# A change to a kernel

A Trainium2 kernel in raw Bass. Each change is traced through the code before it is run; then its result is given, and at the end why.

## The inputs

From the reference program:

~~~python
D_MODEL = 1024
BATCH = 1
SEQ = 256
DEPTH = 2
GRID_W = 64
CTX_LEN = 256
N_EVEN = (DEPTH + 1) // 2
N_ODD = DEPTH // 2
EPS = 1e-6
GLA_HEADS = 4
GLA_DK = D_MODEL // 16
GLA_DV = D_MODEL // 8
GLA_RANK = 16
GLA_TAU = 16.0
GLA_CHUNK = 64
ML_HEADS = 4
ML_D = D_MODEL // 8
ML_CONV = 3
ML_CHUNK = 64
D_INNER = 2 * D_MODEL
SSD_HEADDIM = 64
SSD_HEADS = D_INNER // SSD_HEADDIM
SSD_GROUPS = 4
SSD_HPG = SSD_HEADS // SSD_GROUPS
SSD_STATE = 128
SSD_CONV = 3
SSD_CHUNK = 128
D_FF = 2816
FFN_CONV = 3
GLA_QK = GLA_HEADS * GLA_DK
GLA_V = GLA_HEADS * GLA_DV
ML_W = ML_HEADS * ML_D
EVEN_SIZES = (GLA_QK, GLA_QK, GLA_V, GLA_V, ML_W, ML_W, ML_W, ML_W, 4 * ML_HEADS)
EVEN_IN = sum(EVEN_SIZES)
SSD_BC = SSD_GROUPS * SSD_STATE
SSD_CONV_CH = D_INNER + 2 * SSD_BC
ODD_SIZES = (D_INNER, SSD_CONV_CH, 2 * SSD_HEADS)
ODD_IN = sum(ODD_SIZES)
DEPTH_2 = 1
HEAD_DIM = 64
BRANCH_WIDTH = D_MODEL // 2
N_BRANCHES = 4
Q_BLOCK = 128
FOX_HEADS = BRANCH_WIDTH // HEAD_DIM
LRU_BLOCKS = 8
def setup_inputs(seed=0):
    out = dict(first_inputs(seed))
    for name, value in second_inputs(seed + 1).items():
        if name != "x":
            out[name + "_2"] = value
    return out
def setup_inputs(seed=0):
    import zlib
    import numpy as np
    out = dict(_drawn_inputs(seed))
    spreads = {}
    factors = {'norm_ffn_g': 2.996,
     'ffn_conv_b': 6.872,
     'gla_ab': 7.436,
     'ml_conv_b': 8.0,
     'gla_norm_g': 7.282,
     'ml_norm_g': 3.371,
     'ssd_conv_b': 6.172,
     'ssd_d': 6.419,
     'ssd_norm_g': 3.463,
     'b_forget_2': 21.368,
     'qn_a_2': 8.0,
     'kn_a_2': 8.0,
     'conv_b_2': 5.325,
     'b_rg_a_2': 180.331,
     'b_rg_x_2': 62.397,
     'qn_c_2': 8.0,
     'kn_c_2': 8.0,
     'cmp_pos_2': 29.034,
     'ln_v_g_2': 7.893,
     'b_spatial_2': 2.904}
    for name, (base, spread) in spreads.items():
        noise = np.random.default_rng([zlib.crc32(name.encode()), seed]).standard_normal(out[name].shape)
        drawn = base * np.exp(spread * noise) if base else spread * noise
        out[name] = jnp.asarray(drawn.astype(out[name].dtype))
    for name, factor in factors.items():
        out[name] = (out[name] * factor).astype(out[name].dtype)
    return out
~~~

## The kernel

This version passes the check below. Parts that the changes do not touch are left out, as marked.

~~~python
from contextlib import ExitStack, contextmanager
import numpy as np
import concourse.bass as bass
from concourse import mybir
F32 = mybir.dt.float32
F32R = mybir.dt.float32r
BF16 = mybir.dt.bfloat16
I32 = mybir.dt.int32
ALU = mybir.AluOpType
ACT = mybir.ActivationFunctionType
AX = mybir.AxisListType
P = 128
D = 1024
KD = D // P
CTX, LAT = 256, 256
T = CTX + LAT
# ... lines 17 to 21 left out
FF = 2816
KF = FF // P
GH, GK, GV = 4, 64, 128
GW = GH * GV
GLEVELS = 7
GTAU = 16.0
MH, MD = 4, 128
# ... lines 29 to 37 left out
BANKS = 8
TPB = 8
RING = 5
PARTS = 3
TOGETHER = 3
# ... lines 43 to 47 left out
FIRST_TILE, N_TILES = {}, {}
_n = 0
for _name, _count in SEGMENTS:
# ... lines 51 to 53 left out
N_BLOCKS = _n // TPB
PRODUCT_BLOCKS = list(range(FIRST_TILE["even_in"] // TPB, N_BLOCKS))
def blocks_of(name):
    first = FIRST_TILE[name] // TPB
    return list(range(first, first + N_TILES[name] // TPB))
def spread_among(few, many):
    out, placed = [], 0
    for i, b in enumerate(many):
        while placed < len(few) * (i + 1) // len(many):
            out.append(few[placed])
            placed += 1
# ... lines 65 to 76 stand in the diff
COLUMNS = [
    ("mod_b0", 48), ("mod_b1", 48), ("mix_g0", 8), ("mix_g1", 8), ("ffn_g0", 8), ("ffn_g1", 8), ("final_g", 8),
# ... lines 79 to 86 left out
for _name, _count in COLUMNS:
# ... lines 88 to 90 left out
class Count:
    def __init__(self, sem):
        self.sem, self.base, self.total = sem, 0, 0
    def up(self, n=1):
        self.total += n
        return self.sem, n
    def at(self, n):
        return self.sem, self.base + n
    def now(self):
        return self.sem, self.total
class Kit:
    def __init__(self, nc, ctx, dram):
# ... lines 103 to 105 left out
        def sb(name, shape, dtype=F32):
            return ctx.enter_context(nc.sbuf_tensor(name, shape, dtype))
        self.ring = sb("weight_ring", [P, RING, TPB * P])
        self.w_hi = sb("weights_high", [P, PARTS, TPB * P], F32R)
        self.w_lo = sb("weights_low", [P, PARTS, TPB * P], F32R)
# ... lines 111 to 119 left out
        self.bank = ctx.enter_context(nc.psum_tensor("banks", [P, BANKS, 512], F32))
        def count(name):
            return Count(ctx.enter_context(nc.semaphore(name)))
# ... lines 123 to 129 stand in the diff
        self.spatial_loaded = count("spatial_loaded")
        self.conds, self.silued = count("conditions_loaded"), count("conditions_ready")
# ... lines 132 to 138 stand in the diff
        self.issued = 0
    def col(self, name, i=0, n=1, rows=slice(0, P)):
# ... lines 141 to 148 left out
    def scope(self):
        with ExitStack() as ctx:
            self.scopes.append(ctx)
            yield
            self.scopes.pop()
# ... lines 154 to 158 left out
    def take(self, *shape, dtype=F32):
        self.n_taken += 1
        t = self.scopes[-1].enter_context(self.nc.sbuf_tensor(f"m{self.n_taken}", [P, int(np.prod(shape))], dtype))
        names = "abcde"[:len(shape)]
        if len(shape) == 1:
            return t[:]
        return t[:].rearrange(f"p ({' '.join(names)}) -> p {' '.join(names)}", **dict(zip(names[1:], shape[1:])))
# ... lines 166 to 182 left out
        self.eng, self.step = eng, step
# ... lines 184 to 187 left out
    link(act.activation(out, total, ACT.Ln, bias=eps, scale=scale))
# ... lines 189 to 198 left out
    def __init__(self, products, empty, on="act", conv=None):
        self.products, self.empty, self.on, self.conv, self.of_posts = products, empty, on, conv, False
# ... lines 201 to 206 left out
def token_products(K, tile, width_h, tokens, width, cols=None):
    n = -(-width // P)
    groups = [[] for _ in tokens]
    for k in range(KD):
        t = tile + k * n
        for i, tok in enumerate(tokens):
            ends = i == len(tokens) - 1 and (t + n) % TPB == 0
# ... lines 214 to 225 stand in the diff
    items = [it for r in rounds for it in r]
    free = {"act": free_act, "dve": free_dve}
    rank, count = [], {"act": 0, "dve": 0}
    for it in items:
# ... lines 230 to 232 left out
    RAW, ACC, LAG, CAST_LAG, LOW_LAG = 4, 8, 3, 5, 5
    finishes = np.cumsum([items[e].conv.finish is not None for e in convs]).tolist()
    posts = np.cumsum([items[e].conv.post is not None for e in convs]).tolist()
# ... lines 236 to 241 stand in the diff
    last_of = [it.products[-1].tile // TPB - first for it in items]
    n_blocks = max(last_of) + 1
# ... lines 244 to 246 left out
    mod_places = [(PLACE[b], b) for b in (mods[1] if mods else [])]
    begun = len(K.parts_ready)
    n_known = part0 + n_blocks
# ... lines 250 to 252 left out
    due = np.maximum.accumulate([min(n_known, part0 + b + PARTS) for b in last_of]).tolist()
    due[-1] = n_known
# ... lines 255 to 266 stand in the diff
    K.last_place = last_place
    if mods:
        mods[0].plan(mods[1])
    with nc.Block() as block:
        @block.tensor
        def _(pe):
            e, seen, posts_seen = 0, -1, False
            for r in rounds:
                for j in range(len(r)):
                    if e + j >= banks:
                        q = e + j - banks
                        pe.wait_ge(*free[items[q].on].at(rank[q]))
                for k in range(len(r[0].products)):
                    for j, it in enumerate(r):
                        p = it.products[k]
                        if prepare and j == 0 and e * len(it.products) + k < prepare.n:
                            pe.wait_ge(*prepare.ready.at(e * len(it.products) + k + 1))
# ... lines 284 to 286 left out
                        if b > seen:
                            seen = b
                            pe.wait_ge(*K.parts_ready[part0 + b])
# ... lines 290 to 307 left out
                e += len(r)
        @block.sync
# ... lines 310 to 317 stand in the diff
            wait_loaded(K, act, place)
# ... lines 319 to 330 stand in the diff
                c = items[convs[i]].conv
                if c.finish is None:
                    return
                act.wait_ge(*tapped.at(i + 1))
                c.finish(act, acc[:, i % ACC, 0:c.n]).then_inc(*finished.up())
            def cast_high(i):
# ... lines 337 to 340 left out
                c.post.high(act, acc[:, i % ACC, 0:c.n]).then_inc(*cast.up())
            if prepare:
                prepare.scalar_first(act)
            for g in range(begun, n_ahead):
                high_part(act, g)
# ... lines 346 to 356 stand in the diff
                    n_high += 1
                if it.on != "act":
                    while n_finish < n_conv:
                        finish(n_finish)
                        n_finish += 1
                    while n_cast < n_conv:
                        cast_high(n_cast)
                        n_cast += 1
                    if beside:
                        beside.scalar(act, e, free_dve.at(rank[e]))
                    continue
                act.wait_ge(K.done.sem, done0 + e + 1)
                bank = K.bank[:, e % banks, :]
                if not it.conv:
                    it.empty(act, bank).then_inc(*free_act.up())
# ... lines 372 to 375 left out
                if i >= RAW:
                    act.wait_ge(*tapped.at(i - RAW + 1))
# ... lines 378 to 385 left out
                act.activation(raw[:, i % RAW, 0:c.n], bank[:, 0:c.n], ACT.Copy).then_inc(*free_act.up())
# ... lines 387 to 398 left out
        def _(dve):
# ... lines 400 to 432 left out
            def flush():
                nonlocal n_post, n_rest
                while n_post < i:
                    post(n_post)
                    n_post += 1
                while n_rest < i:
# ... lines 439 to 458 stand in the diff
                if it.conv:
                    group.append(i)
# ... lines 461 to 467 left out
            if mods:
                while mod_places:
                    mods[0].block(dve, *mod_places.pop(0))
# ... lines 471 to 488 stand in the diff
            self.K.release[PLACE[b]] = (self.K.mod_done.sem, self.planned)
    def load(self, sync):
        for c in range(2):
            sync.dma_start(self.cond[:, c, :], self.K.dram["cond"][c].partition_broadcast(P)).then_inc(*self.K.conds.up(16))
# ... lines 493 to 508 stand in the diff
        dve.wait_ge(*K.mod_done.now())
        first = FIRST_TILE["mod0"] // TPB
        for layer in range(2):
            js = [b - first - 48 * layer for b in blocks if (b - first) // 48 == layer]
            if js:
                m = K.mod[:, layer, js[0]:js[-1] + 1, :]
                dve.tensor_tensor(m, m, last(K.col(f"mod_b{layer}", js[0], len(js)), 2), ALU.add)
# ... lines 516 to 544 left out
        def empty(dve, link, bank, n=n):
# ... lines 546 to 556 left out
class Normalise:
    def __init__(self, K, t0, gain, shift_scale=None, rows=None):
        self.rows = rows
        self.K, self.t0, self.gain, self.shift_scale, self.n = K, t0, gain, shift_scale, KD
    def take(self, rows):
        K, self.width = self.K, T - self.t0
        *self.place, self.rstd, amp = (self.rows or rows)[:KD + 2]
        self.amp = amp[:, 0:2 * KD].rearrange("p (w k) -> p w k", k=KD)
        self.rooted, self.scaled, self.normed, self.whole, self.high, self.ready, self.scalar_step = K.counts(7)
        self.parts = [K.h_parts(self.width, k) for k in range(KD)]
    def scalar_first(self, act):
        K = self.K
        rsqrt(act, Link(act, self.scalar_step), self.rstd, K.sum_squares(self.t0), K.small[:, 0:1],
              1.0 / D).then_inc(*self.rooted.up())
    def scalar(self, act):
        K, t0 = self.K, self.t0
        def high_part(k):
            act.wait_ge(*(self.whole if self.shift_scale else self.normed).at(k + 1))
            act.activation(self.parts[k][0], self.place[k], ACT.Copy).then_inc(*self.high.up())
# ... lines 576 to 579 left out
        layer, shift, _scale = self.shift_scale
        act.wait_ge(*self.scaled.at(1))
        for k in range(KD):
            act.wait_ge(*self.normed.at(k + 1))
            for a, b, which in REGIONS:
                if a >= t0:
                    part = self.place[k][:, a - t0:b - t0]
# ... lines 587 to 592 left out
    def vector(self, dve):
        K, t0 = self.K, self.t0
        if self.shift_scale:
            layer, _shift, scale = self.shift_scale
# ... lines 597 to 611 left out
        for k in range(KD):
# ... lines 613 to 616 left out
            dve.tensor_tensor(lo, self.place[k], hi.bitcast(F32), ALU.subtract).then_inc(*self.ready.up())
# ... lines 618 to 639 stand in the diff
            self.square(act, item - 1, self.before)
        self.before = emptied
        if item == KD - 1:
            self.square(act, item, emptied)
    def vector(self, dve, item, emptied):
        k = item - self.first - 1
        if 1 <= k < KD - 2:
# ... lines 647 to 653 stand in the diff
        pe.wait_ge(*self.added.at(KD - 3))
# ... lines 655 to 661 stand in the diff
        pass
class Split:
    LEAD = 3
    def __init__(self, K, pairs, make=None):
        self.K, self.pairs, self.make, self.n = K, pairs, make, len(pairs)
    def take(self, rows):
        self.made, self.high, self.ready = self.K.counts(3)
# ... lines 669 to 675 left out
    def vector(self, dve):
# ... lines 677 to 681 left out
        for i, (whole, hi, lo) in enumerate(self.pairs):
            make(i + self.LEAD)
            dve.wait_ge(*self.high.at(i + 1))
            dve.tensor_tensor(lo, whole, hi.bitcast(F32), ALU.subtract).then_inc(*self.ready.up())
# ... lines 686 to 758 left out
class Gate:
# ... lines 760 to 765 left out
    def low(self, dve, g):
        return dve.tensor_tensor(self.lo, g, self.hi.bitcast(F32), ALU.subtract)
def feed_forward(K, layer, t0, mods=None):
    n = T - t0
    with K.scope():
        gated_hi, gated_lo = K.take(KF, n, dtype=F32R), K.take(KF, n, dtype=F32R)
        with K.activations(KD * n):
            rounds = []
            first = FIRST_TILE[f"up{layer}"]
            for j in range(KF):
                for half in range(2):
                    c = half * KF + j
                    def finish(act, acc):
                        return act.activation(acc, acc, ACT.Silu)
                    conv = Conv(n, K.col(f"conv_w{layer}", 4 * 44 + c), K.col(f"conv_b{layer}", c),
                                conv_taps_ffn(lambda tap, c=c: K.col(f"conv_w{layer}", tap * 44 + c), t0 == 0),
                                finish if half else None, Gate(gated_hi[:, j, :], gated_lo[:, j, :]) if half else None)
# ... lines 783 to 800 stand in the diff
        R = MlstmGates.R
        parts, gcol, ecol = K.take(T, dtype=F32R), K.take(TT, R), K.take(TT, R)
# ... lines 803 to 809 left out
    with K.activations(KD * T):
        parts = Split(K, [(f[name][:, j, :], *K.h_parts(T, base + j))
                          for name, base in (("gg", 0), ("mq", 4)) for j in range(4)])
        run_products(K, first_together(residual_items(K, "even_out", KD, lambda k: K.h_parts(T, k), 0,
                                                      lambda m, which: K.mod[:, 0, 16 + m, which:which + 1])), prepare=parts,
                     beside=SumSquares(K, 0), banks=BANKS - 1)
# ... lines 816 to 822 left out
def even_projection(K, f, modulator):
    first = FIRST_TILE["even_in"]
    rounds, tile = [], first
# ... lines 826 to 849 left out
        rounds.append([Item(g, empty(i)) for i, g in enumerate(groups)])
        tile += 4 * KD
    for dest, m, bias in ((f["low"], 48, None), (f["li"], 36, "ml_li_b"), (f["lf"], 36, "ml_lf_b")):
        def empty(act, bank, dest=dest, m=m, bias=bias):
            if bias is None:
                return act.activation(dest[0:m, :], bank[0:m, :], ACT.Copy)
# ... lines 856 to 862 stand in the diff
    ready, logged, vector_step, scalar_step, pool_step = K.counts(5)
    e = K.take(4, T)
    z = la
    with nc.Block() as block:
# ... lines 867 to 880 left out
        def _(pe):
            for d in range(2):
                for pair in range(2):
                    r = slice(32 * d, 32 * d + 16)
                    pe.matmul(K.bank[:, 2 * d + pair, :], a2[r, pair * P:pair * P + P], f["low"][r, :],
                              start=True, stop=True).then_inc(*ready.up())
# ... lines 887 to 1029 left out
    turned, kept, summed, updated = K.counts(4)
# ... lines 1031 to 1070 left out
    made, squared, rooted, scaled, turned, gated, vector_step = K.counts(7)
    on = spare.rearrange("p i a t -> p (i a t)").rearrange("p (c v) -> p c v", v=GW)
# ... lines 1073 to 1131 left out
        self.K, self.parts, self.gcol, self.ecol = K, parts, gcol, ecol
# ... lines 1133 to 1136 left out
        self.step_a, self.step_v, self.logged, self.cleared, self.ems, self.floored, self.turned = K.counts(7)
# ... lines 1138 to 1141 left out
        link, e = Link(act, self.step_a), self.e
        link(act.activation(e, self.lf, ACT.Abs))
        link(act.activation(e, e, ACT.Exp, scale=-1.0))
# ... lines 1145 to 1152 left out
        link = Link(dve, self.step_v)
# ... lines 1154 to 1159 left out
        link = Link(dve, self.step_v)
# ... lines 1161 to 1179 left out
def mlstm(K, f, parts, gcol, ecol):
# ... lines 1181 to 1187 left out
    raised, scored, kept, eased, exped, weighted, made, unit_done, picks, vector_step = K.counts(10)
    PEAK, QK, OUT = (0, 7), 1, (3, 5)
    UNITS = 2 * MH
    with nc.Block() as block:
# ... lines 1192 to 1233 left out
        def _(dve):
# ... lines 1235 to 1248 left out
            def divide(u):
# ... lines 1250 to 1259 left out
                for t in range(TT):
                    o = K.bank[:, OUT[u % 2] + t // 2, (t % 2) * 256:(t % 2) * 256 + MD]
                    acc = hacc[:, t, h * MD:h * MD + MD]
# ... lines 1263 to 1315 left out
    gatedh, squared, rooted, scaled, turned, vector_step = K.counts(6)
    squares = W[:, 0:2, :, :].rearrange("p u s t -> p (u s t)").rearrange("p (i v) -> p i v", v=MD)
    ss, rt = K.take(TT, MH), K.take(TT, MH)
    with nc.Block() as block:
        @block.vector
        def _(dve):
# ... lines 1322 to 1328 left out
            for c in range(TT):
                dve.wait_ge(*turned.at(c + 1))
# ... lines 1331 to 1344 left out
        def _(pe):
            for c in range(TT):
                pe.wait_ge(*scaled.at(c + 1))
                for h in range(MH):
                    mm = pe.transpose(K.bank[:, c, h * P:h * P + P], hacc[:, c, h * MD:h * MD + MD], K.ident[:])
                mm.then_inc(*turned.up())
    K.stage_end()
def log1p_small(link, dve, e, t, w, w2):
    link(dve.tensor_scalar(t, e, 2.0, None, ALU.add))
    link(dve.reciprocal(t, t))
    link(dve.tensor_tensor(w, e, t, ALU.mult))
    link(dve.tensor_tensor(w2, w, w, ALU.mult))
    link(dve.tensor_scalar(t, w2, 1.0 / 17.0, None, ALU.mult))
    for n in (15, 13, 11, 9, 7, 5, 3):
# ... lines 1359 to 1371 stand in the diff
            back_x = K.take(LT, SI)
            wx = xc.rearrange("p a t -> p (a t)").rearrange("p (c x) -> p c x", c=2)
            ssd_context(K, wx, xt, back_x, bs, dcol, state)
            cb = xt[:, 0:2, :].rearrange("p c x -> p (c x)")[:, 0:2 * SG * 3 * P]
            spare = (bs.rearrange("p c g n -> p (c g n)"), xt[:, 0:2, :].rearrange("p c x -> p (c x)")[:, 2 * SG * 3 * P:])
            cb = cb.rearrange("p (d g b t) -> p d g b t", d=2, g=SG, b=3)
            with K.scope():
                ssd_latent(K, xl, xt[:, LT:TT, :], back_x, bt, ct, cb, state, cum, dcol, spare, xc)
            normed = ssd_combine(K, xl, zs, xc)
        with K.activations(KI * LAT):
            parts = Split(K, [(xl[:, c, :], *K.h_parts(LAT, c)) for c in range(KI)], normed)
# ... lines 1383 to 1389 stand in the diff
        n = T if c < 20 else LAT
        def finish(act, acc, c=c):
            if c < 16:
                act.activation(xc[:, c, :], acc[:, 0:CTX], ACT.Silu)
                return act.activation(xl[:, c, :], acc[:, CTX:T], ACT.Silu)
            return act.activation(bt[:, c - 16, :] if c < 20 else ct[:, c - 20, :], acc, ACT.Silu)
        conv = Conv(n, K.col("ssd_conv_w", 24 + c), K.col("ssd_conv_b", c),
                    conv_taps_1d(lambda tap, c=c: K.col("ssd_conv_w", tap * 24 + c), n // 256), finish)
        rounds.append([Item(tile_products(tile, KD, lambda k, n=n: K.h_parts(T, k, T - n, T), n), None, "act", conv)])
        tile += KD
    rounds.append([Item(tile_products(tile, KD, lambda k: K.h_parts(T, k), T),
                        lambda act, bank: act.activation(dt, bank[0:64, :], ACT.Identity,
                                                         bias=K.col("ssd_dt_b", rows=slice(0, 64)), scale=1.0))])
    tile += KD
    for c in range(KI):
# ... lines 1405 to 1414 stand in the diff
        self.wend, self.acol = K.take(CTX)[self.R, :], K.take(2)[self.R, :]
        self.step_a, self.step_v, self.exped, self.summed, self.decayed, self.ready, self.turned = K.counts(7)
    def scalar(self, act, item, emptied):
        K, e = self.K, self.e
        link = Link(act, self.step_a)
        if item == self.FIRST:
# ... lines 1421 to 1423 left out
            act.activation(e, e, ACT.Exp, scale=-1.0).then_inc(*self.exped.up())
        if item == self.SECOND:
            act.wait_ge(*self.summed.at(1))
            act.activation(self.wend, self.wend, ACT.Exp, scale=-1.0).then_inc(*self.decayed.up())
    def sync(self, sync):
        pass
    def gpsimd(self, pool):
        pass
    def vector(self, dve, item, emptied):
        if item != self.LAST:
            return
        e, w, la, dt, cum, wend = self.e, self.w, self.la, self.dt, self.cum, self.wend
        link = Link(dve, self.step_v)
        dve.wait_ge(*self.exped.at(1))
        log1p_small(link, dve, e, self.t, w, self.w2)
        link(dve.scalar_tensor_tensor(dt, dt, 0.0, e, ALU.max, ALU.add))
        link(dve.tensor_scalar(la, dt, self.acol[:, 0:1], -1.0, ALU.mult, ALU.mult))
        one = w
        link(dve.memset(one, 1.0))
        for a, b in ((0, CTX), (CTX, T)):
            link(dve.tensor_tensor_scan(cum[0:32, a:b], one[0:32, a:b], la[0:32, a:b], 0.0, ALU.mult, ALU.add))
            link(dve.tensor_tensor_scan(cum[32:64, a:b][:, ::-1], one[32:64, a:b], la[32:64, a:b][:, ::-1], 0.0,
                                        ALU.mult, ALU.add))
        dve.tensor_scalar(wend[0:32, :], cum[0:32, 0:CTX], cum[0:32, CTX - 1:CTX], None, ALU.subtract)
        dve.tensor_scalar(wend[32:64, :], cum[32:64, 0:CTX], cum[32:64, 0:1], None, ALU.subtract).then_inc(*self.summed.up())
        dve.wait_ge(*self.decayed.at(1))
        dve.tensor_tensor(wend, wend, dt[:, 0:CTX], ALU.mult).then_inc(*self.ready.up())
        dve.wait_ge(*self.turned.at(1))
        dve.tensor_copy(self.dcol.rearrange("p i h -> p (i h)"), self.K.bank[:, BANKS - 1, 0:6 * 64])
    def tensor(self, pe, item):
        if item != self.LAST:
            return
        pe.wait_ge(*self.ready.at(1))
# ... lines 1457 to 1460 left out
        mm.then_inc(*self.turned.up())
WEND, DT, CUM = 0, 2, 4
def ssd_turn(K, xc, xl, bt, xt, bs):
    nc = K.nc
    turned, kept = K.counts(2)
# ... lines 1466 to 1472 left out
    with nc.Block() as block:
        @block.tensor
        def _(pe):
            for j, (src, _d) in enumerate(jobs):
                if j >= BANKS:
                    pe.wait_ge(*kept.at(j - BANKS + 1))
# ... lines 1479 to 1487 left out
def ssd_context(K, wx, xt, xb, bs, dcol, state):
    nc = K.nc
    weighted, summed, vector_step = K.counts(3)
# ... lines 1491 to 1553 left out
    raised, opened, bounded, exped, weighted, entered, used, added, prepared, vector_step = K.counts(10)
# ... lines 1555 to 1650 left out
    gated, squared, summed, scalar_step = K.counts(4)
# ... lines 1652 to 1697 left out
        self.K = K
        self.rg, self.spatial, self.spatial_b, self.ln = K.take(2, KB, P), K.take(8, P), K.take(P), K.take(BW)
    def load(self, sync):
        K = self.K
        sync.dma_start(self.rg, K.dram["rg_w"]).then_inc(*K.rg_loaded.up(16))
        sync.dma_start(self.spatial, K.dram["spatial_w"]).then_inc(*K.spatial_loaded.up(16))
        sync.dma_start(self.spatial_b[0:8, :], K.dram["spatial_b"]).then_inc(*K.spatial_loaded.up(16))
        sync.dma_start(self.ln, K.dram["ln_v_g"].partition_broadcast(P)).then_inc(*K.spatial_loaded.up(16))
class Pass:
    def __init__(self, q, k, v, row_bias, gate, o, add):
        self.q, self.k, self.v, self.row_bias, self.gate, self.o, self.add = q, k, v, row_bias, gate, o, add
# ... lines 1709 to 1723 left out
    first = FIRST_TILE["in2"]
    rounds, tile = [], first
# ... lines 1726 to 1730 left out
        rounds.append([Item(g, lambda act, bank, i=i: act.activation(f[name][:, i, :], bank[:, 0:width], func))
                       for i, g in enumerate(groups)])
# ... lines 1733 to 1753 left out
    run_products(K, first_together(rounds), prepare=Normalise(K, CTX, "norm2", None, spare), beside=SparseSteps(K, f, n_before, **buffers), banks=4)
NEG = 1e30
SIDE = 3
def attention(K, passes, addmask, beside):
# ... lines 1758 to 1765 left out
    scored, masked, negated, exped, turned, kept, used, emptied, vector_step = K.counts(9)
    SCORE, TURN, OUT, N_SCORE, AHEAD = 0, 4, 6, SIDE, 3
# ... lines 1768 to 1865 left out
    (turned,) = K.counts(1)
# ... lines 1867 to 1891 left out
        self.K, self.f, self.begin, self.o, self.addmask = K, f, begin, o, addmask
        S = self.SLOT
        self.sq, self.rt = f["mg"][:, 28:32, :], f["mg"][:, 24:28, :]
        self.head_ones = K.take(P)
        self.w1, self.w2 = K.take(2, CB // 2, P), K.take(2, P)
# ... lines 1897 to 1904 left out
        self.e, self.one = K.take(LAT)[0:8, :], K.take(LAT)[0:8, :]
# ... lines 1906 to 1911 left out
        K = self.K
# ... lines 1913 to 1915 left out
        link = Link(pool, self.pool_step)
# ... lines 1917 to 1931 left out
        K, f, S, u = self.K, self.f, self.SLOT, item - self.begin
# ... lines 1933 to 1996 left out
        K, f, u = self.K, self.f, item - self.begin
# ... lines 1998 to 2051 left out
        K, f = self.K, self.f
# ... lines 2053 to 2062 left out
        K, f, S, u = self.K, self.f, self.SLOT, item - self.begin
        link = Link(dve, self.vector_step)
# ... lines 2065 to 2132 left out
        self.K, self.f, self.side = K, f, side
        self.xc, self.r, self.ig, self.a, self.m = (K.take(KB, LAT) for _ in range(5))
# ... lines 2135 to 2140 left out
        K, f = self.K, self.f
# ... lines 2142 to 2167 left out
        K, f = self.K, self.f
        link = Link(act, self.scalar_step)
# ... lines 2170 to 2196 left out
        K, f = self.K, self.f
        link = Link(dve, self.vector_step)
        xc, r, ig, a, m, sp = self.xc, self.r, self.ig, self.a, self.m, self.sp
# ... lines 2200 to 2254 left out
def merge(K, f, out):
    nc = K.nc
    branches = ("ga", "gb", "gc", "gd")
    with K.activations(4 * KB * LAT):
        parts = Split(K, [(f[name][:, j, :], *K.h_parts(LAT, 4 * b + j))
                          for b, name in enumerate(branches) for j in range(KB)])
        tmp, total = K.take(LAT), K.take(LAT)
        merged_hi, merged_lo = K.take(KD, LAT, dtype=F32R), K.take(KD, LAT, dtype=F32R)
        first = FIRST_TILE["branch2"]
        rounds = []
# ... lines 2265 to 2278 left out
        run_products(K, rounds, prepare=parts)
        run_products(K, residual_items(K, "out2", KD, lambda k: (merged_hi[:, k, :], merged_lo[:, k, :]), CTX, None))
    (stored,) = K.counts(1)
    with nc.Block() as block:
        @block.sync
        def _(sync):
            sync.dma_start(out, K.x[:, :, CTX:T]).then_inc(*stored.up(16))
            sync.wait_ge(*stored.at(16))
    K.stage_end()
# ... lines 2288 to 2304 stand in the diff
    return a.reshape(-1, P).T
# ... lines 2306 to 2320 left out
        up = v["ffn_w_up"][l]
# ... lines 2322 to 2330 left out
    parts["even_in"] = [feature_tiles(x) for x in (gq, gk, gg, mq, mk)] + [token_tiles(x) for x in (gv, mv, mo)] + \
                       [feature_tiles(small.reshape(D, 3 * P))]
    parts["even_out"] = [feature_tiles(v["even_w_out"][0])]
# ... lines 2334 to 2336 left out
    parts["ssd_in"] = [feature_tiles(w[:, SI:SI + 3072]), feature_tiles(widened(w[:, SI + 3072:])), feature_tiles(w[:, 0:SI])]
    parts["ssd_out"] = [feature_tiles(v["ssd_w_out"][0])]
# ... lines 2339 to 2352 left out
    parts["out2"] = [feature_tiles(v["w_out_2"][0])]
# ... lines 2354 to 2394 left out
    w2 = np.stack([np.tile(v[n][0], (1, 2)) for n in ("cmp_k_w2_2", "cmp_v_w2_2")], axis=1)
# ... lines 2396 to 2423 left out
~~~

## The check

Each version is built for the chip and then run in the instruction-level simulator with its race detector on. The run must end, and the outputs must be finite and agree with the reference within bounds. A version can fail by a data race, a semaphore race, a deadlock, NaN or inf, wrong values, a read of memory that it has not written, or a refusal by the build. The simulator fills memory that was never written with NaN and refuses most reads of bytes that still belong to an earlier tile.

## Change 1, to the kernel above

~~~diff
--- before.py
+++ after.py
@@ -65,12 +65,12 @@
         out.append(b)
     return out
 MOD_FIRST = 16
-MOD_EVEN = 16
-STREAM = blocks_of("mod0")[:MOD_FIRST] \
-    + blocks_of("even_in")[:TOGETHER] \
-    + spread_among(blocks_of("mod0")[MOD_FIRST:] + blocks_of("mod1")[:MOD_EVEN], blocks_of("even_in")[TOGETHER:]) \
-    + blocks_of("even_out") + blocks_of("up0") + spread_among(blocks_of("mod1")[MOD_EVEN:], blocks_of("down0"))
-for _name in ("ssd_in", "ssd_out", "up1", "down1", "in2", "branch2", "out2"):
+MOD_DOWN = 28
+STREAM = blocks_of("mod0")[:MOD_FIRST] + blocks_of("even_in")[:TOGETHER] \
+    + spread_among(blocks_of("mod0")[MOD_FIRST:], blocks_of("even_in")[TOGETHER:]) \
+    + blocks_of("even_out") + blocks_of("up0") + spread_among(blocks_of("mod1")[:MOD_DOWN], blocks_of("down0")) \
+    + blocks_of("ssd_in")[:TOGETHER] + spread_among(blocks_of("mod1")[MOD_DOWN:], blocks_of("ssd_in")[TOGETHER:])
+for _name in ("ssd_out", "up1", "down1", "in2", "branch2", "out2"):
     STREAM += blocks_of(_name)
 PLACE = {b: i for i, b in enumerate(STREAM)}
 assert sorted(STREAM) == list(range(N_BLOCKS))
@@ -123,7 +123,7 @@
         self.loaded = [count(f"weights_loaded{i}") for i in range(RING)]
         self.mod_done = count("modulation_steps")
         self.high_done = count("weights_high_done")
-        self.low_done = {"dve": count("weights_low_done_dve"), "pool": count("weights_low_done_pool")}
+        self.low_done = count("weights_low_done")
         self.used = count("weights_used")
         self.done = count("products_done")
         self.cmp_loaded, self.rg_loaded = count("compression_loaded"), count("recurrence_loaded")
@@ -132,7 +132,6 @@
         self.release = {}
         self.parts_ready = []
         self.parts_used = []
-        self.low_by = []
         self.n_product_blocks, self.last_place = 0, MOD_FIRST
         self.pool = [count(f"stage_signal{i}") for i in range(48)]
         self.free = list(self.pool)
@@ -214,12 +213,12 @@
             groups[i].append(Product(lambda o: o[:, 0:width], t, K.h_parts(width_h, k, tok * P, tok * P + P),
                                      k == 0, k == KD - 1, ends, width / P, True))
     return groups
-def run_products(K, rounds, low_on="dve", mods=None, prepare=None, beside=None, banks=BANKS, on_dve=None):
+def run_products(K, rounds, mods=None, prepare=None, beside=None, banks=BANKS):
     with K.scope():
-        _run_products(K, rounds, low_on, mods, prepare, beside, banks, on_dve)
+        _run_products(K, rounds, mods, prepare, beside, banks)
 def first_together(rounds, n=TOGETHER):
     return [[it for r in rounds[:n] for it in r]] + rounds[n:]
-def _run_products(K, rounds, low_on, mods, prepare, beside, banks, on_dve):
+def _run_products(K, rounds, mods, prepare, beside, banks):
     nc = K.nc
     free_act, free_dve, tapped, finished, multiplied, cast, posted, vector_step = K.counts(8)
     w_hi, w_lo = K.w_hi, K.w_lo
@@ -236,6 +235,8 @@
     if convs:
         n = max(items[e].conv.n for e in convs)
         raw, acc = K.take(RAW, n), K.take(ACC, n)
+        if beside:
+            beside.borrow([raw[:, i, :] for i in range(RAW)])
     done0 = K.done.total
     first = items[0].products[0].tile // TPB
     part0 = K.n_product_blocks
@@ -255,12 +256,9 @@
     if prepare:
         prepare.take([a[:, i, :] for a, m in ((acc, ACC), (raw, RAW)) for i in range(m)] if convs else None)
     for g in range(begun, n_known):
-        by = "dve" if on_dve and g >= part0 and on_dve(g - part0) else low_on
-        low = K.low_done[by]
-        low.total += 1
-        K.low_by.append(by)
-        K.parts_ready.append(low.now())
-        K.release[PLACE[PRODUCT_BLOCKS[g]]] = low.now()
+        K.low_done.up()
+        K.parts_ready.append(K.low_done.now())
+        K.release[PLACE[PRODUCT_BLOCKS[g]]] = K.low_done.now()
     n_ahead = begun
     while prepare and n_ahead < min(n_known, part0 + PARTS) and PLACE[PRODUCT_BLOCKS[n_ahead]] < K.last_place + RING:
         n_ahead += 1
@@ -310,8 +308,6 @@
         def _(sync):
             if beside:
                 beside.sync(sync)
-            if mods and not mods[0].loaded:
-                mods[0].load(sync)
             load_weights(K, sync, last_place)
         def high_part(act, g):
             place = PLACE[PRODUCT_BLOCKS[g]]
@@ -319,12 +315,10 @@
             if g >= PARTS:
                 act.wait_ge(*K.parts_used[g - PARTS])
             act.activation(w_hi[:, g % PARTS, :], K.ring[:, place % RING, :], ACT.Copy).then_inc(*K.high_done.up())
-        def low_part(eng, g, by):
-            if K.low_by[g] != by:
-                return
-            eng.wait_ge(K.high_done.sem, g + 1)
-            eng.tensor_tensor(w_lo[:, g % PARTS, :], K.ring[:, PLACE[PRODUCT_BLOCKS[g]] % RING, :],
-                              w_hi[:, g % PARTS, :].bitcast(F32), ALU.subtract).then_inc(K.low_done[by].sem, 1)
+        def low_part(dve, g):
+            dve.wait_ge(K.high_done.sem, g + 1)
+            dve.tensor_tensor(w_lo[:, g % PARTS, :], K.ring[:, PLACE[PRODUCT_BLOCKS[g]] % RING, :],
+                              w_hi[:, g % PARTS, :].bitcast(F32), ALU.subtract).then_inc(K.low_done.sem, 1)
         @block.scalar
         def _(act):
             def finish(i):
@@ -346,11 +340,6 @@
             if prepare:
                 prepare.scalar(act)
             n_conv, n_finish, n_cast, n_high = 0, 0, 0, n_ahead
-            if mods and not mods[0].loaded:
-                while n_high < min(n_known, part0 + 2):
-                    high_part(act, n_high)
-                    n_high += 1
-                mods[0].silu(act)
             for e, it in enumerate(items):
                 while n_high < due[e]:
                     high_part(act, n_high)
@@ -439,20 +428,21 @@
                     rest(n_rest)
                     n_rest += 1
             for g in range(begun, n_ahead):
-                low_part(dve, g, "dve")
+                low_part(dve, g)
             if prepare:
                 prepare.vector(dve)
             link = Link(dve, vector_step)
             i, n_low, n_post, n_rest = 0, n_ahead, 0, 0
             group = []
             for e, it in enumerate(items):
+                if it.on == "dve":
+                    flush()
                 while mod_places and mod_places[0][0] < PLACE[PRODUCT_BLOCKS[min(due[e], part0 + n_blocks) - 1]]:
                     mods[0].block(dve, *mod_places.pop(0))
                 while n_low < due[e]:
-                    low_part(dve, n_low, "dve")
+                    low_part(dve, n_low)
                     n_low += 1
                 if it.on == "dve":
-                    flush()
                     dve.wait_ge(K.done.sem, done0 + e + 1)
                     it.empty(dve, link, K.bank[:, e % banks, :]).then_inc(*free_dve.up())
                     dve.wait_ge(*free_dve.now())
@@ -471,18 +461,14 @@
                 mods[0].end(dve, mods[1])
         @block.gpsimd
         def _(pool):
-            for g in range(begun, n_ahead):
-                low_part(pool, g, "pool")
             if beside:
                 beside.gpsimd(pool)
-            for g in range(n_ahead, n_known):
-                low_part(pool, g, "pool")
     K.stage_end()
 class Modulator:
     def __init__(self, K, cond):
         self.K, self.cond = K, cond
-        self.unread = K.take(2, D, dtype=BF16)
-        self.planned, self.loaded = K.mod_done.total, False
+        self.unread = K.take(D, dtype=BF16)
+        self.planned = K.mod_done.total
     def plan(self, blocks):
         for b in blocks:
             self.planned += 2
@@ -493,16 +479,15 @@
     def silu(self, act):
         act.wait_ge(*self.K.conds.now())
         act.activation(self.cond, self.cond, ACT.Silu).then_inc(*self.K.silued.up())
-        self.loaded = True
     def block(self, dve, place, b):
         K = self.K
         dve.wait_ge(*K.silued.now())
         layer, j = divmod(b - FIRST_TILE["mod0"] // TPB, 48)
         wait_loaded(K, dve, place)
         for c in range(2):
-            if K.mod_done.total >= 2:
-                dve.wait_ge(K.mod_done.sem, K.mod_done.total - 1)
-            dve.scalar_tensor_tensor(self.unread[:, c, :], K.ring[:, place % RING, :], 1.0, self.cond[:, c, :],
+            if K.mod_done.total:
+                dve.wait_ge(*K.mod_done.now())
+            dve.scalar_tensor_tensor(self.unread, K.ring[:, place % RING, :], 1.0, self.cond[:, c, :],
                                      ALU.mult, ALU.mult, accum_out=K.mod[:, layer, j, c:c + 1]).then_inc(*K.mod_done.up())
     def end(self, dve, blocks):
         K = self.K
@@ -618,22 +603,25 @@
 class SumSquares:
     def __init__(self, K, t0, beside=True, first=0):
         self.first = first
-        self.K, self.t0, self.sq = K, t0, K.take(2, T - t0)
+        self.K, self.t0, self.beside = K, t0, beside
         self.squared, self.added, self.summed = K.counts(3)
-        self.beside, self.acc = beside, K.take(T - t0) if beside else None
+        if not first:
+            self.borrow([K.take(T - t0) for _ in range(3 if beside else 2)])
+    def borrow(self, rows):
+        self.sq, self.acc = rows[0:2], rows[-1]
     def square(self, act, k, made):
         act.wait_ge(*made)
         if self.beside and k >= 3:
             act.wait_ge(*self.added.at(k - 2))
         if not self.beside and k >= 2:
             act.wait_ge(*self.summed.at(k - 1))
-        out = self.acc if self.beside and k == 0 else self.sq[:, k % 2, :]
+        out = self.acc if self.beside and k == 0 else self.sq[k % 2]
         act.activation(out, self.K.x[:, k, self.t0:T], ACT.Square).then_inc(*self.squared.up())
     def total(self, pe, squares, start, stop):
         return pe.matmul(self.K.sum_squares(self.t0), self.K.ones[:], squares, start=start, stop=stop)
     def add(self, pe, k):
         pe.wait_ge(*self.squared.at(k + 1))
-        self.total(pe, self.sq[:, k % 2, :], k == 0, k == KD - 1).then_inc(*self.summed.up())
+        self.total(pe, self.sq[k % 2], k == 0, k == KD - 1).then_inc(*self.summed.up())
     def scalar(self, act, item, emptied):
         item -= self.first
         if item:
@@ -647,7 +635,7 @@
             dve.wait_ge(*self.squared.at(k + 1))
             if k >= 2:
                 dve.wait_ge(*self.added.at(k - 1))
-            dve.tensor_tensor(self.acc, self.acc, self.sq[:, k % 2, :], ALU.add).then_inc(*self.added.up())
+            dve.tensor_tensor(self.acc, self.acc, self.sq[k % 2], ALU.add).then_inc(*self.added.up())
     def tensor(self, pe, item):
         if item - self.first != KD - 1:
             return
@@ -655,7 +643,7 @@
         self.total(pe, self.acc, True, False)
         for k in (KD - 2, KD - 1):
             pe.wait_ge(*self.squared.at(k + 1))
-            self.total(pe, self.sq[:, k % 2, :], False, k == KD - 1)
+            self.total(pe, self.sq[k % 2], False, k == KD - 1)
     def sync(self, sync):
         pass
     def gpsimd(self, pool):
@@ -783,18 +771,10 @@
                     rounds.append([Item(tile_products(first + (2 * j + half) * KD, KD, lambda k: K.h_parts(n, k), n), None, "act", conv)])
             down = residual_items(K, f"down{layer}", KF, lambda k: (gated_hi[:, k, :], gated_lo[:, k, :]), t0,
                                   lambda m, which: K.mod[:, layer, 40 + m, which:which + 1])
-            prepare = Normalise(K, t0, f"ffn_g{layer}", (layer, 24, 32))
-            if not mods:
-                for r in down:
-                    r[0].of_posts = True
-                run_products(K, first_together(rounds) + down, "pool", prepare=prepare,
-                             beside=SumSquares(K, t0, first=len(rounds)), banks=BANKS - 1,
-                             on_dve=lambda b: b >= 2 * KF or b % 4 == 3)
-                return
-            run_products(K, first_together(rounds), "pool", prepare=prepare)
-        with K.scope():
-            modulator = Modulator(K, K.take(2, D))
-            run_products(K, down, "pool", (modulator, mods), beside=SumSquares(K, t0), banks=BANKS - 1)
+            for r in down:
+                r[0].of_posts = True
+            run_products(K, first_together(rounds) + down, mods, Normalise(K, t0, f"ffn_g{layer}", (layer, 24, 32)),
+                         SumSquares(K, t0, first=len(rounds)), BANKS - 1)
 def even_mixer(K, cond_top, a2):
     f, cum = cond_top
     with K.scope():
@@ -856,7 +836,7 @@
             return act.activation(dest[0:m, :], bank[0:m, :], ACT.Identity, bias=K.col(bias, rows=slice(0, m)), scale=1.0)
         rounds.append([Item(tile_products(tile, KD, h, T), empty)])
         tile += KD
-    run_products(K, first_together(rounds), "pool", (modulator, blocks_of("mod0")[MOD_FIRST:] + blocks_of("mod1")[:MOD_EVEN]),
+    run_products(K, first_together(rounds), (modulator, blocks_of("mod0")[MOD_FIRST:]),
                  Normalise(K, 0, "mix_g0", (0, 0, 8)))
 def gla_decays(K, f, a2, la, masks):
     nc = K.nc
@@ -1359,13 +1339,13 @@
         link(dve.scalar_tensor_tensor(t, t, 1.0 / n, w2, ALU.add, ALU.mult))
     link(dve.scalar_tensor_tensor(t, t, 1.0, w, ALU.add, ALU.mult))
     link(dve.tensor_scalar(e, t, 2.0, None, ALU.mult))
-def odd_mixer(K):
+def odd_mixer(K, mods):
     with K.scope():
         zs, xl, xc = K.take(KI, LAT), K.take(KI, LAT), K.take(KI, CTX)
         bt, ct, dt = K.take(SG, T), K.take(SG, LAT), K.take(T)[0:64, :]
         cum, dcol = K.take(T)[0:64, :], K.take(6, 64)
         with K.activations(KD * T):
-            ssd_projection(K, zs, xl, xc, bt, ct, dt, cum, dcol)
+            ssd_projection(K, zs, xl, xc, bt, ct, dt, cum, dcol, mods)
         with K.scope():
             xt, bs, state = K.take(TT, SI), K.take(LT, SG, SN), K.take(2, SI)
             ssd_turn(K, xc, xl, bt, xt, bs)
@@ -1383,7 +1363,7 @@
             run_products(K, residual_items(K, "ssd_out", KI, lambda k: K.h_parts(LAT, k), CTX,
                                            lambda m, which: K.mod[:, 1, 16 + m, which:which + 1]), prepare=parts,
                          beside=SumSquares(K, CTX), banks=BANKS - 1)
-def ssd_projection(K, zs, xl, xc, bt, ct, dt, cum, dcol):
+def ssd_projection(K, zs, xl, xc, bt, ct, dt, cum, dcol, mods):
     first = FIRST_TILE["ssd_in"]
     rounds, tile = [], first
     for c in range(24):
@@ -1405,10 +1385,12 @@
         rounds.append([Item(tile_products(tile, KD, lambda k: K.h_parts(T, k, CTX, T), LAT),
                             lambda act, bank, c=c: act.activation(zs[:, c, :], bank[:, 0:LAT], ACT.Silu))])
         tile += KD
-    run_products(K, first_together(rounds), "pool", prepare=Normalise(K, 0, "mix_g1", (1, 0, 8)), beside=SsdSteps(K, dt, cum, dcol),
+    run_products(K, first_together(rounds), mods, prepare=Normalise(K, 0, "mix_g1", (1, 0, 8)), beside=SsdSteps(K, dt, cum, dcol),
                  banks=BANKS - 1)
 class SsdSteps:
     FIRST, SECOND, LAST = 25, 36, 40
+    def borrow(self, rows):
+        pass
     def __init__(self, K, dt, cum, dcol):
         self.K, self.dt, self.cum, self.dcol, self.R = K, dt, cum, dcol, slice(0, 64)
         self.e, self.t, self.w, self.w2, self.la = (K.take(T)[self.R, :] for _ in range(5))
@@ -2288,17 +2270,17 @@
 def build(nc, dram, out):
     with ExitStack() as ctx:
         K = Kit(nc, ctx, dram)
+        modulator = Modulator(K, K.take(2, D))
         with K.scope():
             features = even_features(K)
             a2 = K.take(256)
             with K.activations(KD * T):
-                modulator = Modulator(K, K.take(2, D))
                 with K.scope():
                     setup(K, modulator, features[0], a2)
                 even_projection(K, features[0], modulator)
             even_mixer(K, features, a2)
-        feed_forward(K, 0, 0, blocks_of("mod1")[MOD_EVEN:])
-        odd_mixer(K)
+        feed_forward(K, 0, 0, (modulator, blocks_of("mod1")[:MOD_DOWN]))
+        odd_mixer(K, (modulator, blocks_of("mod1")[MOD_DOWN:]))
         feed_forward(K, 1, CTX)
         hybrid_layer(K, out)
 def feature_columns(a):
~~~

### Trace

1. The hunks, in order.
   - STREAM: even_in now carries only `mod0[16:]`. `mod1` is spread over down0 (28 blocks) and ssd_in (20). PLACE changes with it.
   - `low_done` becomes one semaphore, and `low_by` goes.
   - `run_products` loses `low_on` and `on_dve`.
   - `beside.borrow` hands over the rows of `raw`.
   - The planning loop counts `low_done` for every part.
   - Sync loses `mods[0].load`, and scalar loses `mods[0].silu`.
   - `low_part` runs on Vector only. GpSimd keeps `beside.gpsimd` alone.
   - `flush()` moves ahead of the modulation and low parts.
   - `unread` shrinks from [2, D] to [D], and each step waits for the one before.
   - SumSquares uses `sq` and `acc` from lent rows or its own takes.
   - `feed_forward` makes one call for both layers.
   - The odd mixer takes `mods`; SsdSteps gets an empty `borrow`.
   - The modulator is taken at the top of `build`.

2. Names and arguments. Does every `beside` with convolutions have `borrow`? SumSquares and SsdSteps do. SparseSteps is not shown with one, but its call passes `spare` as the rows of Normalise, which is needed when `take` receives None, the case without convs. `borrow` is then not called. In `feed_forward` the positions are rounds, mods, prepare, beside, banks, matching the new signature.

3. Lent rows. SumSquares takes raw slots 0, 1 and 3 while convolutions 40 to 43 may still use them. Its first item is 44. Before a non-act item the scalar queue runs `finish` for all remaining convs; conv 43 has half = 1, so it waits `tapped.at(44)` before `beside.scalar`. Normalise's use of raw[0] and raw[1] for `rstd` and `amp` comes at the start of the stage. The widths are 512 and 512 in layer 0, 256 and 256 in layer 1. The rows are free when written.

4. `unread`. With one buffer, step c waits `mod_done.now()`, the full count of all earlier steps, before it overwrites. The Trainium skill warns that a Vector instruction's drain does not make data visible to the next; this wait covers it. `planned` starts from `mod_done.total` at construction and rises by 2 a block, and one object now serves all stages, so release values stay cumulative. `silu` and `load` leave `run_products`; `silued` is a lasting count, and `setup(K, modulator, ...)` took the first modulator through both before, as the removed `loaded` flag kept the first product stage from repeating it. `cond` now lives on. Nothing is lost here.

5. Space in feed-forward 0. Gated parts are 2·22·512·4 = 90112 bytes, activations 2·8·512·4 = 32768 if both parts are whole, raw and acc 12·2048 = 24576, ring 20480, weight parts 24576, x 16384: 208896 before small tensors. The kept modulator adds 8192 + 2048 = 10240, giving 219136. Columns, masks and others are partly left out, so the total cannot be closed against 229376. It remains a possible build refusal, not a shown one.

6. The low parts' move to Vector. GpSimd used to do them in the even projection (`run_products(..., "pool", ...)`), independently of Vector's modulation blocks. Now both are in one Vector stream, in this order per item:
   `while mod_places and mod_places[0][0] < PLACE[...due[e]...]: mods[0].block(...)`
   and only then `while n_low < due[e]: low_part(dve, n_low)`.
   Can a modulation block need a ring slot that a later low part of the same item must free? Release of a product block's place is `K.low_done.now()`, so its low part is what frees the slot; RING is 5.

7. First trips of even_in, part0 = 0. Feature tiles are 2+2+4+4+4 = 16 blocks, one item each, so `last_of` is 0, 1, ..., 15 and due rises one block per item: 3, 4, ..., 18. One new block at a time has one or two modulation blocks just ahead of it. A modulation block at place p needs place p − 5, which is an earlier product block (low part already issued) or an earlier modulation block. These trips move.

8. The middle trip: the first token group (gv). `token_products` has n = 4 and t = tile + 4k, k to 7, so each item spans 32 tiles, 4 blocks. `last_of` goes from 15 (item 15) to 19 (item 16), so due goes from 18 to 22: blocks 18 to 21 become due at once.
   Places: 16 + 3 lead, then 32 modulation blocks spread over 31 − 3 = 28 blocks. Block b has i = b − 3 and place 19 + i + 32(i+1)//28.
   - block 17: 19 + 14 + 17 = 50
   - block 18: 19 + 15 + 18 = 52
   - block 19: 19 + 16 + 19 = 54
   - block 20: 19 + 17 + 20 = 56
   - block 21: 19 + 18 + 21 = 58
   Modulation blocks sit at 51, 53, 55 and 57, all below PLACE of block 21, so Vector runs all four before any low part of this item.

9. The wait at place 57. `wait_loaded(K, dve, 57)` needs the load of slot 57 % 5 = 2, which holds place 52, block 18. That load must wait for `release[52]`, the count after low part 18. Low parts 0 to 17 have been issued; 18 comes after the modulation loop on the very queue that is waiting. The body of `load_weights` is left out, but `K.release` is filled for this purpose, and a load without it would overwrite block 18 unread.
   Could another engine free it? GpSimd no longer runs `low_part`, and scalar's high part 18 only raises `high_done`. `flush()` does not run low parts. Vector waits for the load, the load for Vector: a cycle whatever the timing.

10. Other stages. In down0 an item is 22 tiles, so due jumps by two or three blocks with about 1.27 modulation blocks to each; the same order applies, but this comes after the stall. Moving `flush()` ahead at item 44 is itself sound: due[43] = 46 has blocks 44 and 45 already split, so the tensor queue can use them and scalar can go on to its casts.

11. Forecast. The space total is possible but unproven. The cycle at item 16 of the even projection is met on every schedule: Vector waits for place 57 while the low part that frees place 52 stands behind it. The expected failure is a deadlock.

Verdict before the run: it deadlocks (chance of passing: 10 in 100).

### Result

The version deadlocked.

~~~text
DeadlockException: Deadlock detected!
simulate(): machine quiescent with 40 timeline(s) still parked — deadlock:
  core 0 I-1165: parked on SemWait { wait: SyncWait { sync_type: semaphore, id: 107, ant_name: Some("weights_low_done"), wait_mode: sem_ge_imm, wait_value: Some(19), wait_reg: None }, receive_overhead_ns: 0 }
  core 0 I-1379: parked on SemWait { wait: SyncWait { sync_type: semaphore, id: 103, ant_name: Some("weights_loaded3"), wait_mode: sem_ge_imm, wait_value: Some(192), wait_reg: None }, receive_overhead_ns: 4 }
  core 0 I-1668: parked on SemWait { wait: SyncWait { sync_type: semaphore, id: 102, ant_name: Some("weights_loaded2"), wait_mode: sem_ge_imm, wait_value: Some(192), wait_reg: None }, receive_overhead_ns: 11 }
  core 0 I-1788: parked on SemWait { wait: SyncWait { sync_type: semaphore, id: 96, ant_name: Some("barrier_Pool_Activation_PE_DVE_SP_gather"), wait_mode: sem_ge_imm, wait_value: Some(4), wait_reg: None }, receive_overhead_ns: 8 }
  core 0 I-755: parked on SemWait { wait: SyncWait { sync_type: semaphore, id: 107, ant_name: Some("weights_low_done"), wait_mode: sem_ge_imm, wait_value: Some(19), wait_reg: None }, receive_overhead_ns: 29 }
[cut]
~~~

## Trying a fix

Step 9 found this: weights_low_done stands short of 19, low part 18, while a timeline waits for weights_loaded2 at 192. Vector must take modulation and low parts in place order. Two more waits share the fault: `flush()` before item 44's low parts, and SsdSteps' sums at LAST.

~~~diff
--- before.py
+++ after.py
@@ -436,12 +436,11 @@
             group = []
             for e, it in enumerate(items):
-                if it.on == "dve":
-                    flush()
-                while mod_places and mod_places[0][0] < PLACE[PRODUCT_BLOCKS[min(due[e], part0 + n_blocks) - 1]]:
-                    mods[0].block(dve, *mod_places.pop(0))
                 while n_low < due[e]:
+                    while mod_places and mod_places[0][0] < PLACE[PRODUCT_BLOCKS[n_low]]:
+                        mods[0].block(dve, *mod_places.pop(0))
                     low_part(dve, n_low)
                     n_low += 1
                 if it.on == "dve":
+                    flush()
                     dve.wait_ge(K.done.sem, done0 + e + 1)
                     it.empty(dve, link, K.bank[:, e % banks, :]).then_inc(*free_dve.up())
@@ -1413,5 +1412,7 @@
         pass
     def vector(self, dve, item, emptied):
-        if item != self.LAST:
+        if item == self.LAST:
+            self.weigh(dve)
+        if item != self.SECOND:
             return
         e, w, la, dt, cum, wend = self.e, self.w, self.la, self.dt, self.cum, self.wend
@@ -1429,6 +1430,7 @@
         dve.tensor_scalar(wend[0:32, :], cum[0:32, 0:CTX], cum[0:32, CTX - 1:CTX], None, ALU.subtract)
         dve.tensor_scalar(wend[32:64, :], cum[32:64, 0:CTX], cum[32:64, 0:1], None, ALU.subtract).then_inc(*self.summed.up())
+    def weigh(self, dve):
         dve.wait_ge(*self.decayed.at(1))
-        dve.tensor_tensor(wend, wend, dt[:, 0:CTX], ALU.mult).then_inc(*self.ready.up())
+        dve.tensor_tensor(self.wend, self.wend, self.dt[:, 0:CTX], ALU.mult).then_inc(*self.ready.up())
         dve.wait_ge(*self.turned.at(1))
         dve.tensor_copy(self.dcol.rearrange("p i h -> p (i h)"), self.K.bank[:, BANKS - 1, 0:6 * 64])
~~~

In place order each slot's release precedes the wait for its next load. At item 44 high part 48, at down0 place 10, needs low part 46 at place 5, so, with scalar issuing its high parts before its remaining finishes and casts, `flush()` must follow the low parts. Scalar waits for `summed` at item 36, so Vector now sums there and does not first need item 37's high part. The failing build reached simulation, so space fits. Left-out hook positions and the post waits remain the risk, a moderate one. Chance of passing: 73 in 100.

The patched version passed the check.

The pass bears out the nested modulation loop: it puts low part 18 ahead of the wait for place 57, which is the reported cycle. The patched version was not run on a chip. The try's "must take modulation and low parts in place order" is stricter than the need: place order is enough, but what is needed is only that each release comes ahead of the wait for the load that depends on it. The cause's "Two more waits share the fault" and the forecast's "`flush()` must follow" were not tested by a run of their own. They are read from the code, and rest in part on left-out post waits and hook positions. Those hunks give up the early flush and SsdSteps' summing at LAST.

## Why change 1 failed

One in-order queue that both frees ring slots and waits for their later loads must not place such a wait ahead of the release that its load needs; here RING and `K.release` say which release that is. In the earlier kernel the modulation loop also stood first, but `low_on` was "pool", so GpSimd freed the slots on its own queue. A chip would hang too: the Trainium skill's page on hangs names unsatisfiable semaphore waits as a cause. Not run.

The trace in hindsight. The forecast was right, and steps 8 and 9 decided it.

The result settles step 5's doubt: the program was built. The Trainium skill gives about 208 KiB (212992 bytes) usable, which step 5's 219136 exceeds, so either that sum is too high or this build allows more than the page's figure.

Step 2 on SparseSteps, step 4 on `setup`, step 9 on `load_weights` and step 10 on the tensor queue's post waits rested on left-out lines.

Step 10 left open whether the failing order of modulation and low parts also stalls down0. By count it does not: due jumps by at most three blocks, the first and last of them at most five places apart (block b of down0 is at b + 28(b+1)//22 from its start), so each modulation block ahead of them reuses a slot from before the window.

Step 10 calls the early `flush()` sound, and its reason misses a wait. At item 44 scalar issues high parts 46 to 48 before its remaining finishes and casts. High part 48, at down0 place 10, needs the load that low part 46, at place 5, releases, and that low part would stand behind `flush()` on Vector. `Gate.low` reads the high part that scalar's cast writes, so a flush that takes in those low parts must wait for scalar, and the cycle closes. The bodies of `post` and `rest` are left out and no run reached this place, so this is read from the code, not shown.

The trace also missed the odd projection. In SsdSteps scalar waits for `summed` at item 36, while Vector raises it at item 40. With the low parts on Vector, that queue first needs the high part of item 37, which scalar issues only after its wait. This holds if the hooks are called in item order; their calls are left out, and no run tested it alone.

To carry over. When work that frees ring slots moves onto a queue that also waits for later loads of that ring, list that queue's order by stream place for each kind of item, and first for the one whose due blocks span the most places. No wait may stand ahead of the release that its load needs, whether it waits for the load itself or for another engine that does.
